# A change to a kernel

A Trainium2 kernel in raw Bass. Each change is traced through the code before it is run; then its result is given, and at the end why.

## The inputs

From the reference program:

~~~python
D_MODEL = 2048
BATCH = 1
SEQ = 512
DEPTH = 1
D_M = D_MODEL
N_M_HEADS = 8
M_V_DIM = D_M // N_M_HEADS
M_QK_DIM = M_V_DIM // 2
D_QK = N_M_HEADS * M_QK_DIM
D_G = D_MODEL
N_G_HEADS = 8
G_DIM = D_G // N_G_HEADS
D_MIX = D_M + D_G
CHUNK = 128
CONV_W = 4
EPS = 1e-6
COL_SIZES = (D_QK, D_QK, D_M, D_M, D_M, N_M_HEADS, N_M_HEADS, D_G, D_G, D_G)
D_IN = sum(COL_SIZES)
_first_inputs = first_inputs
_narrow_inputs = first_inputs
DEPTH_2 = 2
N_META = 16
D_MIX_2 = D_MODEL
CONV_W_2 = D_MIX_2 // 4
CONV_K = 31
HEAD_DIM = 64
N_HEADS = (D_MIX_2 // 2) // HEAD_DIM
N_KV = 4
GROUP = N_HEADS // N_KV
ATT_W = N_HEADS * HEAD_DIM
KV_W = N_KV * HEAD_DIM
WINDOW = 128
BLOCK = 128
ROT_DIM = HEAD_DIM // 4
ROPE_THETA = 500000.0
LRU_W = D_MIX_2 // 4
LRU_HEADS = 8
LRU_HEAD_DIM = LRU_W // LRU_HEADS
LRU_CONV_K = 4
LRU_C = 8.0
IN_WIDTHS = (CONV_W_2, CONV_W_2, CONV_W_2,
             ATT_W, KV_W, KV_W, ATT_W,
             LRU_W, LRU_W)
IN_TOTAL = sum(IN_WIDTHS)
LN_EPS = 1e-5
def setup_inputs(seed=0):
    out = dict(first_inputs(seed))
    for name, value in second_inputs(seed + 1).items():
        if name != "x":
            out[name + "_2"] = value
    return out
def setup_inputs(seed=0):
    import zlib
    import numpy as np
    out = dict(_drawn_inputs(seed))
    spreads = {}
    factors = {'ln_in_g_2': 2.855,
     'conv_dw_b_2': 8.0,
     'conv_ln_g_2': 52.567,
     'conv_ln_b_2': 53.044,
     'conv_pw_b_2': 38.531,
     'attn_sinks_2': 47.819,
     'lru_conv_b_2': 7.919,
     'lru_ba_2': 196.26,
     'lru_bx_2': 64.0,
     'ln_in_b_2': 3.76}
    for name, (base, spread) in spreads.items():
        noise = np.random.default_rng([zlib.crc32(name.encode()), seed]).standard_normal(out[name].shape)
        drawn = base * np.exp(spread * noise) if base else spread * noise
        out[name] = __import__('jax').numpy.asarray(drawn.astype(out[name].dtype))
    for name, factor in factors.items():
        out[name] = (out[name] * factor).astype(out[name].dtype)
    return out
~~~

## The kernel

This version passes the check below. Parts that the changes do not touch are left out, as marked.

~~~python
from contextlib import ExitStack
import numpy as np
import concourse.bass as bass
from concourse import mybir
F32 = mybir.dt.float32
F32R = mybir.dt.float32r
ACT = mybir.ActivationFunctionType
ALU = mybir.AluOpType
AX = mybir.AxisListType
ds = bass.ds
P = 128
D = 2048
# ... lines 13 to 15 left out
H = 8
# ... lines 17 to 25 left out
NM = 16
L = NM + S
# ... lines 28 to 32 left out
HD = 64
PAIR = HD // 4 // 2
NKV = 4
GROUP = 4
NH = NKV * GROUP
BLK = 128
# ... lines 39 to 81 left out
REAL = slice(NM, L)
# ... lines 83 to 88 left out
K_MASK = K_MASK0 + NM + BLK
K_CAUS = K_MASK + NM + 2 * BLK
K_COS = K_CAUS + NM
K_SIN = K_COS + L
K_ALL = K_SIN + L
# ... lines 94 to 113 left out
def program(nc, a, out):
# ... lines 115 to 127 left out
    with ExitStack() as ctx:
# ... lines 129 to 133 left out
            def take(self, name, shape, dt=F32):
                size = 4
                for n in shape[1:]:
                    size *= n
                t = nc.alloc_sbuf_tensor_at(name, shape, dt, offset=self.at)
                self.at += (size + 31) // 32 * 32
                assert self.at <= limit, (name, self.at - limit)
                return t
        r0 = Region(base)
        ps = Banks(ctx.enter_context(nc.psum_tensor("ps", [P, 8, 512], F32)))
# ... lines 144 to 147 left out
        ROWS_AT, SLOTS_AT = 64, 128
# ... lines 149 to 154 left out
        r0.at = wl_at + 64 + 4 * 4 * 256 * 4
        raw_at = r0.at
        raw = r0.take("w_raw", [P, 4, 4, 256])
        whb = nc.alloc_sbuf_tensor_at("w_high_blocks", [P, 4, KH, P], F32R, offset=placed(wh_at, SLOTS_AT))
        wlb = nc.alloc_sbuf_tensor_at("w_low_blocks", [P, 4, KH, P], F32R, offset=placed(wl_at, SLOTS_AT))
        wr = nc.alloc_sbuf_tensor_at("w_raw_blocks", [P, 4, KH, P], F32, offset=raw_at)
        ident = r0.take("ident", [P, P])
        ones = r0.take("ones", [P, P])
        tri_at = r0.at
# ... lines 164 to 167 left out
        at = r0.take("a_t", [P, ST, H])
        big = placed(r0.at, ROWS_AT)
        x1_at = [placed(at_, ROWS_AT) for at_ in (xh_at, xl_at)]
        assert all(v + KT * S * 4 <= at_ + KT * L * 4 for v, at_ in zip(x1_at, (xh_at, xl_at)))
        xh1 = nc.alloc_sbuf_tensor_at("x_high_rows", [P, KT, S], F32R, offset=x1_at[0])
        xl1 = nc.alloc_sbuf_tensor_at("x_low_rows", [P, KT, S], F32R, offset=x1_at[1])
        xs = nc.alloc_sbuf_tensor_at("x_scaled", [P, ST, D], F32, offset=big)
        ym_at = big + KT * S * 4
        xn = nc.alloc_sbuf_tensor_at("x_natural", [P, ST, D], F32, offset=ym_at)
# ... lines 177 to 180 left out
        yst = nc.alloc_sbuf_tensor_at("y_stage", [P, KT, S], F32, offset=big)
        acc = nc.alloc_sbuf_tensor_at("acc", [P, KT, S], F32, offset=ym_at)
        BLOCK = KH * SH * 4
        rx_ = Region(big)
        sblk, sf = {}, {}
        for n, name in ((B_S2, "s2"), (B_S1, "s1"), (B_S3, "s3")):
            hi_ = rx_.take(name + "_high", [P, KH, SH], F32R)
            sf[n] = nc.alloc_sbuf_tensor_at(name + "_sum", [P, KH, SH], F32, offset=rx_.at)
# ... lines 189 to 196 left out
        rg = Region(big + 2 * BLOCK)
# ... lines 198 to 204 left out
        assert rg.at <= big + 4 * BLOCK
        ws = nc.alloc_sbuf_tensor_at("w_spatial_natural", [P, H, P], F32, offset=big + 4 * BLOCK)
        rs = Region(big + 6 * BLOCK)
# ... lines 208 to 210 left out
        shared = rs.at
# ... lines 212 to 216 left out
        vf_at = rb.at
        vg = rb.take("v_gelu", [P, ST, DV])
        vgf = nc.alloc_sbuf_tensor_at("v_gelu_feature_major", [P, 2, S], F32, offset=vf_at)
        ug = rb.take("u_gelu", [P, 2, S])
        zg = rb.take("z_silu_g", [P, 2, S])
        s4_at = rb.at
        vn = rb.take("v_normed", [P, ST, DV])
        s4f = nc.alloc_sbuf_tensor_at("s4_sum", [P, KH, SH], F32, offset=s4_at)
# ... lines 225 to 230 left out
        assert rc.at <= work
# ... lines 232 to 235 left out
        zz_at = rc.at
        zz = rc.take("z_silu_m", [P, 2, S])
        vf = nc.alloc_sbuf_tensor_at("v_feature_major", [P, 2, S], F32, offset=zz_at)
        bc = rc.take("gate_bc", [P, 2, S])
        pj_at = rc.at
        pj = rc.take("p_tiles", [P, 5 * 256])
        sq = nc.alloc_sbuf_tensor_at("square", [P, 2, S], F32, offset=pj_at)
# ... lines 243 to 247 left out
        r2 = Region(big)
        res = r2.take("residual", [P, KT, L])
        y2_at = r2.at
        y2 = r2.take("y_layer", [P, KT, L])
        work2 = r2.at
        rr = Region(big)
        qrw = rr.take("q_roped", [P, 2, L])
        krw = rr.take("k_roped", [P, 2, L])
        v2_at = rr.at
        v2 = rr.take("v_tokens", [P, 3, L])
# ... lines 258 to 264 stand in the diff
        kshape = rr.take("shape_constants", [P, K_ALL - K_MASK])
        mas = kshape[:, 0:K_CAUS - K_MASK]
        mca = kshape[:, K_CAUS - K_MASK:K_COS - K_MASK]
        cos = kshape[:, K_COS - K_MASK:K_SIN - K_MASK]
        sin = kshape[:, K_SIN - K_MASK:K_ALL - K_MASK]
        assert rr.at <= y2_at, rr.at - y2_at
        chi = nc.alloc_sbuf_tensor_at("c_high", [P, CT, L], F32R, offset=big)
        clo = nc.alloc_sbuf_tensor_at("c_low", [P, CT, L], F32R, offset=big + CT * L * 4)
        cgt = nc.alloc_sbuf_tensor_at("c_gate_silu", [P, CT, L], F32, offset=big + 2 * CT * L * 4)
        rw = Region(work2)
        P1, PW = 2 * NM + BLK, 2 * NM + BLK + 3 * (NM + 2 * BLK)
        pb = rw.take("p_block", [P, 2, PW])
        pts = (pt0, rw.take("p_transposed_odd", [P, 7 * BLK]))
        agt = rw.take("a_gate_silu", [P, 2, L])
        cra = rw.take("c_raw", [P, TAPS - 1 + L])
        t1 = rw.take("tmp1", [P, L])
        rx = rw.take("rx_raw", [P, RTAPS + L])
        cacc = rw.take("c_partial", [P, L])
# ... lines 283 to 295 stand in the diff
        pq_g = nc.alloc_sbuf_tensor_at("product_copy_out", [P, SH], F32, offset=S3G + 2 * BLOCK + KH * P * 4)
        u2_g = nc.alloc_sbuf_tensor_at("partial_copy_out", [P, SH], F32, offset=S3G + 2 * BLOCK + KH * P * 4 + SH * 4)
        assert S3G + 2 * BLOCK + KH * P * 4 + 2 * SH * 4 <= limit
        sf_g = {n: nc.alloc_sbuf_tensor_at(f"out_sum{n}", [P, KH, SH], F32, offset=o)
                for n, o in ((B_S3, S3G + BLOCK), (B_S2, ym_at + 2 * BLOCK), (B_S1, ym_at + 3 * BLOCK), (B_S4, rn.at))}
        sblk_g = dict(sblk)
        sblk_g[B_S3] = (nc.alloc_sbuf_tensor_at("out_s3_high", [P, KH, SH], F32R, offset=S3G),
                        nc.alloc_sbuf_tensor_at("out_s3_low", [P, KH, SH], F32R, offset=S3G + BLOCK))
        mnat = nc.alloc_sbuf_tensor_at("meta_natural", [NM, D], F32, offset=rn.at)
# ... lines 305 to 313 left out
        csq = nc.alloc_sbuf_tensor_at("c_square", [P, CT, L], F32, offset=big + 3 * CT * L * 4)
        gbc = nc.alloc_sbuf_tensor_at("out_scale_bc", [P, D], F32, offset=ro.at + L * 4)
        bbc = nc.alloc_sbuf_tensor_at("out_bias_bc", [P, D], F32, offset=ro.at + L * 4 + D * 4)
        assert ro.at + L * 4 + 2 * D * 4 <= rn.at
        rn.at = (rn.at + 31) // 32 * 32
# ... lines 319 to 324 left out
        wh2 = nc.alloc_sbuf_tensor_at("w_high_last", [P, 4, 4, 256], F32R, offset=big)
        wl2 = nc.alloc_sbuf_tensor_at("w_low_last", [P, 4, 4, 256], F32R, offset=big + 4 * 4 * 256 * 4)
        assert 2 * 4 * 4 * 256 * 4 <= KT * L * 4
        htok = nc.alloc_sbuf_tensor_at("h_tokens", [P, ST, D], F32, offset=y2_at)
        def sem(name):
            return ctx.enter_context(nc.semaphore(name))
# ... lines 331 to 367 left out
        res_out = sem("res_out")
        c_last, sq_last = sem("c_last"), sem("sq_last")
        res_in = [sem(f"res_in{c}") for c in range(4)]
# ... lines 371 to 378 stand in the diff
        pt_done, pt_evac, pv_done, o_taken = sem("pt_done"), sem("pt_evac"), sem("pv_done"), sem("o_taken")
        c_taken, rw_in, r_conved, r_mm, r_act, r_act2, r_w, r_sqrt, lru_done, pads_ok = (
            sem("c_taken"), sem("rw_in"), sem("r_conved"), sem("r_mm"), sem("r_act"), sem("r_act2"), sem("r_w"), sem("r_sqrt"),
# ... lines 382 to 413 left out
        def _(sp):
# ... lines 415 to 444 left out
            with sp.Fori(PLAIN + 1, H) as h:
                for n, c in enumerate((C_VG, C_U, C_ZG)):
                    load_blocks(S_SGU + 3 * h - 3 * PLAIN + n, c + DV * h, c + DV * h + P)
            with sp.Fori(0, H) as h:
# ... lines 449 to 474 left out
            with sp.Fori(1, 8) as d:
# ... lines 476 to 505 left out
        def _(pool):
# ... lines 507 to 572 left out
            for l in range(LAYERS):
                real = l + 1 == LAYERS
                cc = REAL if real else slice(0, L)
# ... lines 576 to 580 left out
                with pool.Fori(0, NKV) as g:
                    pool.wait_ge(r_mm, 2 * NKV * l + 2 * g)
# ... lines 583 to 587 left out
                    G = NKV * l + g
# ... lines 589 to 591 left out
                    def normed(i):
# ... lines 593 to 598 left out
                        pool.tensor_tensor(p, p, small[:, 36:37].broadcast_to([P, NM + BLK]), ALU.mult).then_inc(p_first, 1)
# ... lines 600 to 626 left out
                if not real:
                    pool.wait_ge(r_conved, NKV * (l + 1))
                    parameters(l + 1)
            pool.wait_ge(lru_done, NKV * LAYERS)
# ... lines 631 to 633 left out
        def _(pe):
# ... lines 635 to 867 left out
            def norm_mean(n, q):
                c = span(n)[q]
                bank = ps[:, 4 + q, 0:c.stop - c.start]
                pe.wait_ge(ln_local, 2 * n + q + 1)
                pe.matmul(bank, early[:], dif[:, c], start=True, stop=False)
                for d in range(EARLY, KT):
                    last = pe.matmul(bank, ones[:], res[:, d, c], start=False, stop=(d == KT - 1))
                last.then_inc(ln_mean, 1)
            def norm_var(n, q):
                c = span(n)[q]
                w = c.stop - c.start
                bank = ps[:, 6 + q, 0:w]
                if n == 0:
                    pe.wait_ge(sq_last, last_squares(n, q) - LAST)
                    for d in range(LAST):
                        pe.matmul(bank, ones[:], fsq[:, d, H0 - w:H0], start=(d == 0), stop=False)
                pe.wait_ge(ln_m2, 2 * n + q + 1)
                pe.matmul(bank, ones[:], dsqs[:, c], start=(n > 0), stop=False)
                pe.wait_ge(sq_last, last_squares(n, q))
                for d in range(LAST):
                    last = pe.matmul(bank, ones[:], csl[:, d, 0:w], start=False, stop=(d == LAST - 1))
                last.then_inc(ln_mm, 1)
            def product(U, m, bank, tok, fill=None, end=None, hook=None):
                dst = ps[:, bank, 0:tok.stop - tok.start]
# ... lines 892 to 931 left out
            with pe.Fori(1, 6) as d:
                unit(U_OUT_M + d, 2 * KT, tok=slice(NM, L))
            finish(0, U_OUT_M + 6, 2 * KT, (slice(NM, H0), COLS[1]))
            def sum_features(src, n, bank, parts):
                for d in range(n):
                    for q, c in enumerate(parts):
                        last = pe.matmul(ps[:, bank + q, 0:c.stop - c.start], ones[:], src(d)[:, c],
                                         start=(d == 0), stop=(d == n - 1))
                return last
            for l in range(LAYERS):
# ... lines 942 to 961 left out
                unit(U + O_GRP, fill, wide=True, real=(real, real))
                def group(g, ending=None):
                    V = U + O_GRP + 4 * g
# ... lines 965 to 975 stand in the diff
                                pe.wait_ge(mo_ready, 2 * G)
# ... lines 977 to 987 stand in the diff
                            pe.wait_ge((p_first, p_ready)[n], A + i + 1)
                        pe.wait_ge(pt_evac, 4 * A + 4 * i + n)
                        if n == 1 and i == 2 and not real:
                            meta_queries(0)
                        c0 = NM if n == 0 else P1 + (n - 1) * (NM + 2 * BLK)
                        pe.transpose(ps[:, 6, 0:BLK], pb[:, i % 2, c0:c0 + BLK], ident[:])
                        if n > 0:
                            pe.transpose(ps[:, 6, BLK:2 * BLK], pb[:, i % 2, c0 + NM:c0 + NM + BLK], ident[:])
                            c0 += BLK
                        last = pe.transpose(ps[:, 6, 2 * BLK:3 * BLK], pb[:, i % 2, c0 + NM:c0 + NM + BLK], ident[:])
                        if n == 0 and not real:
                            last = pe.matmul(ps[:, 6, 3 * BLK:3 * BLK + NM], pb[:, i % 2, 0:BLK], ident[:, 0:NM],
                                             start=True, stop=True)
                        last.then_inc(pt_done, 1)
                    def meta_queries(c):
                        y = y2[:, ds(Y_ATT + 2 * g + c, 1), S:S + NM].squeeze(1)
                        return pe.matmul(ps[:, 6, 3 * BLK + 2 * NM:3 * BLK + 3 * NM], vm[:], y, start=True, stop=True)
                    def value_pair(c):
                        pe.wait_ge(o_taken, 2 * G + c)
                        if c == 0:
                            pe.wait_ge(vz_ready, G + 1)
                        pe.wait_ge(pt_evac, 4 * A + 8 * c + 8)
                        for b in range(ST):
                            e = min(b + 2, ST)
                            for h in range(2):
                                pe.matmul(ps[h * HD:(h + 1) * HD, 7, b * BLK:e * BLK], vz[:, b, :],
                                          pts[h][:, 2 * b * BLK:(b + e) * BLK], start=(b == 0),
# ... lines 1015 to 1026 left out
                    def recur(t):
                        if t == 0:
                            pe.wait_ge(r_conved, G + 1)
                            pe.wait_ge(rw_in, 64 * (G + 1))
                            pe.wait_ge(s_taken, 4 * A + 18)
                        else:
                            pe.wait_ge(r_act, 2 * G + 1)
# ... lines 1034 to 1054 left out
                def c_mean(n):
                    if n != 6:
                        return
                    pe.wait_ge(r_act, 2 * NKV * (l + 1))
                    pe.wait_ge(o_taken, 2 * NKV * (l + 1))
                    pe.wait_ge(c_taken, NKV * (l + 1))
                    if not real:
                        pe.wait_ge(mo_ready, 2 * NKV * (l + 1))
# ... lines 1063 to 1066 left out
                for g in range(NKV - 1):
                    group(g)
                group(NKV - 1, c_mean)
# ... lines 1070 to 1085 left out
                if not real:
                    with pe.Fori(0, 6) as d:
# ... lines 1088 to 1141 left out
        def _(act):
            passed_blocks = landed_blocks = 0
            def high(U, j):
# ... lines 1145 to 1147 left out
                act.activation(wh[:, j], raw[:, j], ACT.Copy).then_inc(hi_ready, 1)
# ... lines 1149 to 1153 left out
            def take(U, m, dst, src, fn=ACT.Copy, **kw):
                passed(U, m)
                act.activation(dst, src, fn, **kw).then_inc(evac, 1)
# ... lines 1157 to 1159 left out
            def gate_high(j):
                act.wait_ge(raw_full[j], 32)
                act.activation(wh[:, j, :, 0:2 * GW], raw[:, j, :, 0:2 * GW], ACT.Copy).then_inc(hi_ready, 1)
# ... lines 1163 to 1183 left out
            act.activation(par[:, 1, 0:ROWS1], ps[:, 1, 0:ROWS1], ACT.Copy).then_inc(par_ok, 1)
# ... lines 1185 to 1202 left out
            def high_block(s, i, slot, free):
# ... lines 1204 to 1212 left out
                act.activation(whb[:, slot], weight(s, i), ACT.Copy).then_inc(hi_ready, 1)
            def keep_p1(s, banks):
                act.wait_ge(piece_used, done(s, B_A11))
                act.wait_ge(c22, s + 1)
                act.activation(pq_at(s)[:], ps[:, banks[0], 0:SH], ACT.Copy).then_inc(pq_ok, 1)
            def keep_u2(s, banks):
                act.wait_ge(piece_used, done(s, B_S2))
                act.wait_ge(c12, s + 1)
                act.activation(u2_at(s)[:], ps[:, banks[0], 0:SH], ACT.Copy).then_inc(u2_ok, 1)
            def keep_q5(s, banks):
                act.wait_ge(piece_used, done(s, B_S1))
                act.wait_ge(c11, s + 2)
                act.activation(pq_at(s)[:], ps[:, banks[2], 0:SH], ACT.Copy).then_inc(pq_ok, 1)
# ... lines 1226 to 1234 left out
            def split_high(n, src, blocks=sblk):
                for q in range(2):
                    k = slice(4 * q, 4 * q + 4)
                    act.activation(blocks[n][0][:, k, :], src[:, k, :], ACT.Copy).then_inc(s_high, 1)
            act.sem_inc(c21, 1)
            for h in range(PLAIN):
# ... lines 1241 to 1276 left out
                if h == 0:
# ... lines 1278 to 1282 left out
                    act.activation(at[:].rearrange("p i h -> p (i h)"), ps[:, 7, 0:ST * H], ACT.Copy, scale=-1.0).then_inc(at_ok, 1)
# ... lines 1284 to 1310 left out
            def fill_piece(j, src, to, x=xh):
                for k in (4 * j, 4 * j + 2):
                    act.activation(x[:, k:k + 2, to], src[:, k:k + 2, :], ACT.Copy).then_inc(xh_done, 2)
# ... lines 1314 to 1465 left out
            def norm_mean(n, q):
                act.wait_ge(ln_mean, 2 * n + q + 1)
                c = span(n)[q]
                act.activation(mub[:, c], ps[:, 4 + q, 0:c.stop - c.start], ACT.Copy, scale=1.0 / D).then_inc(mu_ok, 1)
# ... lines 1470 to 1487 left out
            def finish(n, U, base, t, toks, K):
# ... lines 1489 to 1492 left out
                def part(s, V):
                    act.wait_ge(tmp_used, base + s + 1)
                    bank = (0, 2, 1, 3, 0, 2, 1, 3)[s]
                    take(V, s % 2, t[:, s % 2, 0:w[s // 4]], ps[:, bank, 0:w[s // 4]])
# ... lines 1497 to 1500 left out
                for m in range(2):
                    act.wait_ge(tmp_used, base + 2 + m + 1)
                    act.wait_ge(half_done, 2 * n + m + 1)
                    act.activation(t[:, m, 0:w[0]], ps[:, 1 + 2 * m, 0:w[0]], ACT.Copy).then_inc(half_evac, 1)
# ... lines 1505 to 1538 left out
            for l in range(LAYERS):
# ... lines 1540 to 1542 left out
                cc = REAL if real else slice(0, L)
                norm_mean(l, 1)
                square_last(l, 1)
                take(U + O_K, 0, krw[:, 0, COLS[0]], ps[:, 0, 0:H0])
# ... lines 1547 to 1551 left out
                take(U + O_K, 1, krw[:, 1, COLS[0]], ps[:, 2, 0:H0])
# ... lines 1553 to 1557 left out
                act.activation(v2[:, 0:2, 0:256], ps[:, 1, :].rearrange("p (b n) -> p b n", b=2), ACT.Copy)
# ... lines 1559 to 1564 left out
                take(U + O_K2, 0, krw[:, 0, COLS[1]], ps[:, 1, 0:L - H0])
                for j in range(4):
                    high(U + O_GRP, j)
                take(U + O_K2, 1, krw[:, 1, COLS[1]], ps[:, 2, 0:L - H0])
                act.wait_ge(zeros_ok, l + 1)
# ... lines 1570 to 1576 stand in the diff
                act.drain()
                act.activation(small[:, 41:45], plr(PL_LAM, CT), ACT.Abs)
                act.drain()
                act.activation(small[:, 41:45], small[:, 41:45], ACT.Exp, scale=-1.0).then_inc(lam_exp, 1)
# ... lines 1581 to 1585 left out
                def group(gp, s):
                    g = 2 * gp + s
                    V = U + O_GRP + 4 * g
                    G = NKV * l + g
# ... lines 1590 to 1596 stand in the diff
                            last = act.activation(z[:, e, 0:NM], k[:, 0:NM], ACT.Copy)
                        return last
                    def values():
                        act.wait_ge(pv_done, A)
                        for q in range(2):
                            act.activation(vz[:, 2 * q:2 * q + 2, :], v2[:, 1:3, ds(H0 * q + HD * g, HD)], ACT.Copy)
                        v = v2[0:NM, 0, ds(HD * g, HD)]
                        act.activation(vm[0:NM, 0:HD], v, ACT.Copy)
                        act.activation(vm[32:32 + NM, HD:2 * HD], v, ACT.Copy).then_inc(vz_ready, 1)
                    def exps(i):
                        act.wait_ge(att_max, A + i + 1)
                        w = NM + 2 * BLK
# ... lines 1609 to 1617 left out
                    def turned(i, n):
# ... lines 1619 to 1621 left out
                        if n == 0:
                            if i >= 2:
                                act.wait_ge(pv_done, A + i - 1)
                            if not real:
                                act.activation(y[:, S:S + NM], ps[0:NM, 6, 3 * BLK:3 * BLK + NM], ACT.Copy)
                        if n == 1 and i == 2 and not real:
                            meta_out(0)
                        act.activation(y[:, n * BLK:(n + 1) * BLK], ps[0:NM, 6, 0:BLK], ACT.Copy)
                        if n == 0:
                            act.activation(pts[i % 2][:, 0:BLK], ps[:, 6, 2 * BLK:3 * BLK], ACT.Copy).then_inc(pt_evac, 1)
                        else:
                            act.activation(pts[i % 2][:, (2 * n - 1) * BLK:(2 * n + 1) * BLK], ps[:, 6, BLK:3 * BLK], ACT.Copy)\
                               .then_inc(pt_evac, 1)
                    def meta_out(c):
                        act.wait_ge(o_taken, 2 * G + c)
                        act.activation(mo[:], ps[:, 6, 3 * BLK + 2 * NM:3 * BLK + 3 * NM], ACT.Copy).then_inc(mo_ready, 1)
                    def gate(t, dst, b):
                        act.wait_ge(r_mm, 2 * G + t + 1)
                        act.activation(two(dst), halves(4), ACT.Sigmoid, bias=pl[:, 1, ds(b - P + g, 1)]).then_inc(r_act, 1)
                    def swap_pairs(t):
# ... lines 1642 to 1648 stand in the diff
                    high(V + 1, 0)
# ... lines 1650 to 1660 stand in the diff
                    high(V + 2, 1)
                    high(V + 2, 2)
                    exps(0)
                    act.wait_ge(o_taken, 2 * G)
# ... lines 1665 to 1670 left out
                    act.wait_ge(c_gated, G + 1)
# ... lines 1672 to 1697 left out
                    act.wait_ge(c_part, G + 1)
# ... lines 1699 to 1709 left out
                    act.wait_ge(r_w, G + 1)
                    act.activation(rth[:], rth[:], ACT.Sqrt).then_inc(r_sqrt, 1)
                for gp in range(NKV // 2):
                    group(gp, 0)
                    group(gp, 1)
                act.wait_ge(lru_done, NKV * (l + 1))
# ... lines 1716 to 1719 left out
                for d in range(CT):
                    act.wait_ge(cn_c, CT * l + d + 1)
                    act.activation(csq[:, d, cc], y2[:, Y_CONV + d, cc], ACT.Square).then_inc(cn_sq, 1)
# ... lines 1723 to 1728 left out
                for d in range(CT):
                    act.wait_ge(cn_t, CT * l + d + 1)
                    act.activation(y2[:, Y_CONV + d, cc], y2[:, Y_CONV + d, cc], ACT.Silu, bias=pl[:, 1, PL_CLB - P + d:PL_CLB - P + d + 1])
                    act.drain()
                    act.activation(chi[:, d, cc], y2[:, Y_CONV + d, cc], ACT.Copy).then_inc(cn_hi, 1)
                take(C + 1, 0, cols(cgt[:, 2, :]), banks(0), ACT.Silu)
                for j in range(4):
                    high(C + 2, j)
                    if j < 3:
                        fill_piece(j, y2[:, :, cc], cc)
# ... lines 1739 to 1750 left out
                for t in range(CT):
                    act.wait_ge(y_conv, CT * l + t + 1)
                    act.activation(xh[:, Y_CONV + t, cc], y2[:, Y_CONV + t, cc], ACT.Copy).then_inc(xh_done, 1)
# ... lines 1754 to 1767 left out
            def residual_tokens(n):
                act.wait_ge(ht_done, n + 1)
                for e in range(2):
                    k = 2 * OUT_ORDER[n] + e
                    act.activation(htok[:, :, k * P:(k + 1) * P], ps[:, 4 + 2 * (n % 2) + e, :].rearrange("p (i n) -> p i n", i=ST),
                                   ACT.Copy, scale=ALPHA).then_inc(ht_evac, 1)
# ... lines 1774 to 1780 left out
            for j in range(4):
                act.wait_ge(raw_full[j], 32 * W + landed_blocks + 32)
                act.activation(wh2[:, j], raw[:, j], ACT.Copy).then_inc(hi_ready, 1)
# ... lines 1784 to 1788 left out
        def _(dve):
            passed_blocks = 0
            def low(U, j):
                dve.wait_ge(hi_ready, 4 * U + passed_blocks + j + 1)
                dve.tensor_tensor(wl[:, j], raw[:, j], f(wh[:, j]), ALU.subtract).then_inc(lo_ready, 1)
            def lows(U, js=range(4)):
                for j in js:
                    low(U, j)
# ... lines 1797 to 1837 left out
            for j in range(4):
                dve.wait_ge(hi_ready, j + 1)
                dve.tensor_tensor(wl[:, j, :, 0:2 * GW], raw[:, j, :, 0:2 * GW], f(wh[:, j, :, 0:2 * GW]), ALU.subtract).then_inc(lo_ready, 1)
            dve.wait_ge(par_ok, 1)
            for d in range(KT):
                dve.wait_ge(xh_done, d + 1)
                dve.scalar_tensor_tensor(xl1[:, d, :], ps[:, 2 + d % 6, :], par[:, 0, PR_NORM + d:PR_NORM + d + 1],
                                         f(xh1[:, d, :]), ALU.mult, ALU.subtract).then_inc(x_ready, 1)
# ... lines 1846 to 1864 left out
            def low_block(s, i, slot):
                dve.wait_ge(hi_ready, done(s, i))
                dve.tensor_tensor(wlb[:, slot], weight(s, i), f(whb[:, slot]), ALU.subtract).then_inc(lo_ready, 1)
# ... lines 1868 to 1872 left out
            def sum_3(s):
                dve.drain()
                dve.wait_ge(raw_full[3], landed(s))
                dve.scalar_tensor_tensor(w12, w12, -1.0, w22, ALU.mult, ALU.subtract).then_inc(w_summed, 1)
# ... lines 1877 to 1886 left out
            def out_22(s, banks, dst):
                dve.wait_ge(pq_ok, 2 * s + 2)
                dve.wait_ge(piece_used, done(s, B_S3))
                dve.tensor_tensor(dst, pq_at(s)[:], ps[:, banks[0], 0:SH], ALU.subtract).then_inc(c22, 1)
            def out_12(s, banks, dst):
                dve.wait_ge(u2_ok, s + 1)
                dve.wait_ge(piece_used, done(s, B_S4))
                dve.tensor_tensor(dst, ps[:, banks[2], 0:SH], u2_at(s)[:], ALU.subtract).then_inc(c12, 1)
# ... lines 1895 to 1937 left out
            def split_low(n, src, first, blocks=sblk):
                for q in range(2):
                    k = slice(4 * q, 4 * q + 4)
                    dve.wait_ge(s_high, first + q + 1)
                    dve.tensor_tensor(blocks[n][1][:, k, :], src[:, k, :], f(blocks[n][0][:, k, :]), ALU.subtract).then_inc(s_low, 1)
# ... lines 1943 to 2182 left out
            def norm_tiles(n, q, split, beside):
                c = span(n)[q]
                for d in range(KT + 2 if split else KT):
# ... lines 2186 to 2191 left out
                    if split and d >= 2:
                        e = d - 2
                        dve.wait_ge(xh_done, (3 + 3 * n + q) * KT + e + 1)
                        dve.tensor_tensor(xl[:, e, c], y2[:, e, c], f(xh[:, e, c]), ALU.subtract).then_inc(x_ready, 1)
# ... lines 2196 to 2251 left out
            for n, a_, b_, op in ((B_S3, yst[:, K1, T2], yst[:, K1, T1], ALU.subtract), (B_S2, sf_g[B_S3], yst[:, K2, T2], ALU.subtract),
                                  (B_S1, yst[:, K1, T2], yst[:, K2, T2], ALU.subtract), (B_S4, sf_g[B_S2], yst[:, K2, T1], ALU.add)):
# ... lines 2254 to 2260 left out
            for d in range(PLAIN_G):
                U = U_OUT_G + d
                if d + 1 < PLAIN_G:
                    lows(U + 1)
# ... lines 2265 to 2278 left out
            for e in range(8 - PLAIN_G):
# ... lines 2280 to 2300 left out
                low(U_OUT_M, 0)
                out_22(s, banks, tmp[:, 1, SH:S])
                low(U_OUT_M, 1)
                out_12(s, banks, tmp[:, 1, 0:SH])
                for j in range(4):
                    fill_piece(j, yst, slice(NM, L), 2 * KT)
                    if j == 1:
                        low(U_OUT_M, 2)
                        low(U_OUT_M, 3)
# ... lines 2310 to 2330 left out
            lows(U_OUT_M + 1)
# ... lines 2332 to 2334 left out
            with dve.Fori(1, 5) as d:
                lows(U_OUT_M + d + 1)
                for m in range(2):
                    add_m(d, m)
            lows(U_OUT_M + 6)
# ... lines 2340 to 2348 left out
            for l in range(LAYERS):
                U = U_LAYER + N_LAYER * l
                real = l + 1 == LAYERS
                cols, banks = shape_of(real)
                cc = REAL if real else slice(0, L)
                dve.drain()
                dve.memset(small[:, 59:60], LN_EPS)
# ... lines 2356 to 2363 stand in the diff
                lows(U + O_GRP)
                dve.wait_ge(lam_exp, l + 1)
                z, w, q, p = small[:, 41:45], small[:, 45:49], small[:, 49:53], small[:, 53:57]
                log1p(w, q, p, z)
                dve.tensor_scalar(z, plr(PL_LAM, CT), -1.0, 0.0, ALU.mult, ALU.max)
                dve.drain()
                dve.scalar_tensor_tensor(z, p, 2.0, z, ALU.mult, ALU.add)
                dve.drain()
# ... lines 2372 to 2378 stand in the diff
                    k = krw[:, m, :]
                    dve.drain()
                    dve.tensor_tensor(t1[:], swap[:, m, :], sin, ALU.mult)
# ... lines 2382 to 2388 stand in the diff
                    W3 = NM + 2 * BLK
                    ns = ST if real else ST + 1
                    def scored(i, n):
                        dve.wait_ge(s_done, 4 * A + 4 * i + n + 1)
                        w = W3 if n else NM + BLK
                        c0 = P1 + (n - 1) * W3 if n else NM
                        ins = dve.scalar_tensor_tensor(pb[:, i % 2, c0:c0 + w], ps[:, 4 + n % 2, 0:w],
                                                       float(HD) ** -0.5, mas if n else ma0[:], ALU.mult, ALU.add)
                        if n == 0 and not real:
                            ins = dve.scalar_tensor_tensor(pb[:, i % 2, 0:NM], ps[:, 4, 160:160 + NM],
                                                           float(HD) ** -0.5, mca, ALU.mult, ALU.add)
# ... lines 2400 to 2414 left out
                    def taps(a0, a1):
                        dve.drain()
                        if a0 == PTAPS:
                            dve.wait_ge(c_gated, G + 1)
                        for j in range(a0, a1):
                            wj = pl[:, 0, ds(CT * j + g, 1)]
                            tap = cra[:, j + cc.start:j + cc.stop]
                            if j == PTAPS:
                                dve.tensor_scalar(cacc[:, cc], tap, wj, pl[:, 0, ds(PL_DWB + g, 1)], ALU.mult, ALU.add)
                            else:
                                dve.scalar_tensor_tensor(cacc[:, cc], tap, wj, cacc[:, cc], ALU.mult, ALU.add)
                            dve.drain()
                    def attended(c):
                        dve.wait_ge(pv_done, A + 2 * c + 2)
                        if not real:
                            dve.wait_ge(mo_ready, 2 * G + c + 1)
                        dve.wait_ge(evac, 2 * (V + 2) + c + 1)
                        y = y2[:, ds(Y_ATT + 2 * g + c, 1), :].squeeze(1)
                        ins = dve.tensor_tensor(y[:, NM:L], ps[:, 7, :], agt[:, c, NM:L], ALU.mult)
                        if not real:
# ... lines 2435 to 2450 stand in the diff
                    scored(0, 2)
                    low(V + 2, 1)
                    scored(0, 3)
                    low(V + 2, 2)
                    scored(1, 0)
                    summed(0)
                    low(V + 2, 3)
# ... lines 2458 to 2466 left out
                    low(V + 3, 0)
                    scored(2, 2)
                    low(V + 3, 1)
                    taps(13, 14)
                    scored(2, 3)
                    low(V + 3, 2)
                    scored(3, 0)
                    summed(2)
                    low(V + 3, 3)
# ... lines 2476 to 2492 left out
                    low(V + 4, 0)
                    taps(17, 18)
                    low(V + 4, 1)
                    taps(18, 19)
                    low(V + 4, 2)
                    taps(19, 20)
                    low(V + 4, 3)
# ... lines 2500 to 2502 left out
                    dve.wait_ge(c_part, G + 1)
                    ct = y2[:, ds(Y_CONV + g, 1), :].squeeze(1)
                    dve.tensor_tensor(ct[:, cc], ct[:, cc], cacc[:, cc], ALU.add).then_inc(c_taken, 1)
                    dve.wait_ge(r_act2, G + 1)
# ... lines 2507 to 2512 left out
                    dve.wait_ge(r_sqrt, G + 1)
# ... lines 2514 to 2518 left out
                    dve.tensor_tensor(rgx[:, cc], rth[:, cc], rgs[:, cc], ALU.mult).then_inc(lru_done, 1)
                C = U + O_CG
                yc = lambda d: y2[:, Y_CONV + d, cc]
                yw = lambda d: y2[:, Y_CONV + d, :]
                dve.drain()
                lows(C + 1, range(3))
# ... lines 2525 to 2527 left out
                low(C + 1, 3)
                dve.wait_ge(cn_rt, l + 1)
                dve.reciprocal(lrb[:, cc], lrb[:, cc])
                dve.drain()
                for d in range(CT):
                    dve.scalar_tensor_tensor(yc(d), yc(d), plc(PL_CLG + d), lrb[:, cc], ALU.mult, ALU.mult).then_inc(cn_t, 1)
                for d in range(CT):
                    dve.wait_ge(cn_hi, CT * l + d + 1)
                    dve.tensor_tensor(clo[:, d, cc], yc(d), f(chi[:, d, cc]), ALU.subtract).then_inc(c_ready, 1)
                for j in range(4):
                    low(C + 2, j)
                    if j < 3:
                        fill_piece(j, y2[:, :, cc], cc, (5 + 3 * l) * KT)
# ... lines 2541 to 2544 left out
                for t in range(CT):
# ... lines 2546 to 2548 left out
                    dve.tensor_tensor(yc(t), yc(t), cgt[:, t, cc], ALU.mult).then_inc(y_conv, 1)
                    low(W + 1, t)
                for t in range(CT):
                    dve.wait_ge(xh_done, (5 + 3 * l) * KT + Y_CONV + t + 1)
                    dve.tensor_tensor(xl[:, Y_CONV + t, cc], yc(t), f(xh[:, Y_CONV + t, cc]), ALU.subtract).then_inc(x_ready, 1)
# ... lines 2554 to 2576 left out
            def add_tokens(n, i0, i1, d, e):
                w = slice(256 * d, 256 * (d + e))
                bank = ps[:, n, 0:256 * e * (i1 - i0)].rearrange("p (i n) -> p i n", i=i1 - i0)
# ... lines 2580 to 2594 left out
            for j in range(4):
                dve.wait_ge(hi_ready, 4 * W + passed_blocks + j + 1)
                dve.tensor_tensor(wl2[:, j], raw[:, j], f(wh2[:, j]), ALU.subtract).then_inc(lo_ready, 1)
# ... lines 2598 to 2615 left out
def shape_constants():
# ... lines 2617 to 2622 left out
    own = np.where(i[None, :] <= i[:, None], np.float32(0), neg)
# ... lines 2624 to 2654 left out
~~~

## The check

Each version is built for the chip and then run in the instruction-level simulator with its race detector on. The run must end, and the outputs must be finite and agree with the reference within bounds. A version can fail by a data race, a semaphore race, a deadlock, NaN or inf, wrong values, a read of memory that it has not written, or a refusal by the build. The simulator fills memory that was never written with NaN and refuses most reads of bytes that still belong to an earlier tile.

## Change 1, to the kernel above

~~~diff
--- before.py
+++ after.py
@@ -258,7 +258,7 @@
         hole = v2_at + NKV * HD * 4
         mo = nc.alloc_sbuf_tensor_at("meta_out", [P, NM], F32, offset=hole)
         vm = nc.alloc_sbuf_tensor_at("v_meta_pair", [P, P], F32, offset=hole + NM * 4)
-        kz = rr.take("k_zero_padded", [P, 2, 3, NM + 2 * BLK])
+        ks = rr.take("k_high_low", [P, 2, 3, NM + 2 * BLK], F32R)
         vz = rr.take("v_group", [P, ST, HD])
         pt0 = rr.take("p_transposed_even", [P, 7 * BLK])
         shape_at = rr.at
@@ -283,13 +283,17 @@
         wa = nc.alloc_sbuf_tensor_at("w_a_diag", [P, P], F32, offset=tri_at)
         wx = rw.take("w_x_diag", [P, P])
         ma0 = rw.take("first_mask", [P, NM + BLK])
+        swap_at = rw.at
         swap = rw.take("swapped_pairs", [P, 2, L])
+        qst = (nc.alloc_sbuf_tensor_at("q_even_heads", [P, 2, L], F32R, offset=big),
+               nc.alloc_sbuf_tensor_at("q_odd_heads", [P, 2, L], F32R, offset=swap_at))
         assert rw.at <= limit
         assert L * 4 <= PW * 4 and 3 * L * 4 <= 2 * PW * 4
         rcv = nc.alloc_sbuf_tensor_at("r_conv", [P, L], F32, offset=work2)
         rga = nc.alloc_sbuf_tensor_at("r_gate_a", [P, L], F32, offset=work2 + L * 4)
         rth = nc.alloc_sbuf_tensor_at("r_tanh", [P, L], F32, offset=work2 + 2 * L * 4)
         rgs = t1
+        roped = (t1, cacc)
         rn = Region(ro.at)
         S3G = big + 77824
         wt_g = nc.alloc_sbuf_tensor_at("w_sum_out", [P, KH, P], F32, offset=S3G + 2 * BLOCK)
@@ -371,8 +375,9 @@
         shape_in, pl_in, pl_tr, pl_ok, sink_in = (
             sem("shape_in"), sem("pl_in"), sem("pl_tr"), sem("pl_ok"), sem("sink_in"))
         rope_done, k_roped = sem("rope_done"), sem("k_roped")
-        q_swapped, k_swapped = (sem("q_swapped0"), sem("q_swapped1")), sem("k_swapped")
-        kz_ready, vz_ready, mo_ready = sem("kz_ready"), sem("vz_ready"), sem("mo_ready")
+        stack_high, stack_low = sem("stack_high"), sem("stack_low")
+        pairs_swapped = sem("pairs_swapped0"), sem("pairs_swapped1")
+        vz_ready, mo_ready = sem("vz_ready"), sem("mo_ready")
         p_first = sem("p_first")
         s_done, s_taken, att_max, att_exp, p_ready = (
             sem("s_done"), sem("s_taken"), sem("att_max"), sem("att_exp"), sem("p_ready"))
@@ -965,11 +970,11 @@
                     G = NKV * l + g
                     A = NH * l + GROUP * g
                     def score(i, n):
-                        q = qrw[:, i // 2, :]
+                        q = qst[i % 2][:, i // 2, :]
                         bank = 4 + n % 2
+                        if n == 0 and i % 2 == 0:
+                            pe.wait_ge(stack_low, 3 * G + i // 2 + 2)
                         if n == 0 and i == 0:
-                            pe.wait_ge(rope_done, 2 * G + 2)
-                            pe.wait_ge(kz_ready, G + 1)
                             pe.wait_ge(pl_ok, l + 1)
                             pe.wait_ge(r_act, 2 * G)
                             if not real:
@@ -977,11 +982,13 @@
                         pe.wait_ge(s_taken, 4 * A + 4 * i + n + 1)
                         tq = NM + n * BLK
                         w = NM + (2 if n else 1) * BLK
-                        last = pe.matmul(ps[:, bank, 0:w], q[:, tq:tq + BLK], kz[:, i % 2, max(n - 1, 0), 0:w],
-                                         start=True, stop=True)
+                        for m in range(2):
+                            last = pe.matmul(ps[:, bank, 0:w], q[:, tq:tq + BLK], ks[:, m, max(n - 1, 0), 0:w],
+                                             start=(m == 0), stop=(m == 1))
                         if n == 0 and not real:
-                            last = pe.matmul(ps[:, bank, 160:160 + NM], q[:, 0:BLK], kz[:, i % 2, 0, 0:NM],
-                                             start=True, stop=True)
+                            for m in range(2):
+                                last = pe.matmul(ps[:, bank, 160:160 + NM], q[:, 0:BLK], ks[:, m, 0, 0:NM],
+                                                 start=(m == 0), stop=(m == 1))
                         last.then_inc(s_done, 1)
                     def turn(i, n):
                         if n < 2:
@@ -1570,7 +1577,7 @@
                 act.wait_ge(evac, 2 * (U + O_K2) + 2)
                 for o in (0, PAIR, HD, HD + PAIR):
                     d = o ^ PAIR
-                    act.dma_start(swap[d:d + PAIR, :, :], krw[o:o + PAIR, :, :]).then_inc(k_swapped, 16)
+                    act.dma_start(swap[d:d + PAIR, :, :], krw[o:o + PAIR, :, :]).then_inc(pairs_swapped[0], 16)
                 act.wait_ge(pl_tr, l + 1)
                 act.activation(pl[:, 0, :], ps[:, 4, 0:P], ACT.Copy)
                 act.activation(pl[:, 1, 0:ROWS_L2], ps[:, 5, 0:ROWS_L2], ACT.Copy).then_inc(pl_ok, 1)
@@ -1590,7 +1597,7 @@
                     A = NH * l + GROUP * g
                     def keys(h):
                         k = krw[s * HD:(s + 1) * HD, ds(gp, 1), :].squeeze(1)
-                        z = kz[h * HD:(h + 1) * HD, h]
+                        z = ks[h * HD:(h + 1) * HD, 0]
                         for e in range(3):
                             act.activation(z[:, e, NM:], k[:, NM + e * BLK:NM + (e + 2) * BLK], ACT.Copy)
                         for e in range(3):
@@ -1642,7 +1649,13 @@
                         act.wait_ge(evac, 2 * V + t + 1)
                         for o in (0, PAIR, HD, HD + PAIR):
                             d = o ^ PAIR
-                            act.dma_start(swap[d:d + PAIR, t, cc], qrw[o:o + PAIR, t, cc]).then_inc(q_swapped[t], 16)
+                            act.dma_start(swap[d:d + PAIR, t, cc], qrw[o:o + PAIR, t, cc]).then_inc(pairs_swapped[t], 16)
+                    def queries(t):
+                        act.wait_ge(rope_done, 2 * G + t + 1)
+                        for h in range(2):
+                            o = h * HD
+                            last = act.activation(qst[h][o:o + HD, t, cc], roped[t][o:o + HD, cc], ACT.Copy)
+                        last.then_inc(stack_high, 1)
                     act.wait_ge(s_done, 4 * A)
                     take(V, 0, cols(qrw[:, 0, :]), banks(0))
                     swap_pairs(0)
@@ -1650,11 +1663,13 @@
                     values()
                     high(V + 1, 1)
                     keys(0)
-                    keys(1).then_inc(kz_ready, 1)
+                    keys(1).then_inc(stack_high, 1)
                     high(V + 1, 2)
                     take(V, 1, cols(qrw[:, 1, :]), banks(2))
                     swap_pairs(1)
                     high(V + 1, 3)
+                    queries(0)
+                    queries(1)
                     act.wait_ge(c_taken, G)
                     take(V + 1, 0, two(cra[:, TAPS - 1:]), halves(0))
                     high(V + 2, 0)
@@ -2356,8 +2371,6 @@
                 dve.drain()
                 lows(U + O_K2)
                 dve.memset(cra[:, 0:TAPS - 1], 0.0)
-                dve.memset(kz[HD:P, 0], 0.0)
-                dve.memset(kz[0:HD, 1], 0.0)
                 dve.memset(vm[:], 0.0)
                 dve.memset(swap[:], 0.0)
                 dve.memset(rx[:, 0:RTAPS - 1], 0.0).then_inc(zeros_ok, 1)
@@ -2372,7 +2385,7 @@
                 dve.tensor_scalar(w, z, -8.0, None, ALU.mult)
                 dve.tensor_scalar(q, z, 8.0, None, ALU.mult)
                 dve.wait_ge(shape_in, 32 * (l + 1))
-                dve.wait_ge(k_swapped, 64 * (l + 1))
+                dve.wait_ge(pairs_swapped[0], 64 * (NKV * l + l + 1))
                 dve.wait_ge(sink_in, 16 * (l + 1))
                 dve.wait_ge(res_out, 32 * (l + 1))
                 for m in range(2):
@@ -2382,7 +2395,7 @@
                     dve.tensor_tensor(k, k, cos, ALU.mult)
                     dve.drain()
                     dve.tensor_tensor(k, k, t1[:], ALU.add).then_inc(k_roped, 1)
-                with dve.Fori(0, NKV) as g:
+                for g in range(NKV):
                     V = U + O_GRP + 4 * g
                     G = NKV * l + g
                     A = NH * l + GROUP * g
@@ -2435,16 +2448,41 @@
                             ins = dve.tensor_tensor(y[:, 0:NM], mo[:], agt[:, c, 0:NM], ALU.mult)
                         ins.then_inc(o_taken, 1)
                     def rope(t):
-                        q = qrw[:, t, :]
+                        q, r = qrw[:, t, :], roped[t]
                         dve.drain()
-                        dve.wait_ge(q_swapped[t], 64 * (G + 1))
-                        dve.tensor_tensor(t1[:, cc], swap[:, t, cc], sin[:, cc], ALU.mult)
+                        dve.wait_ge(pairs_swapped[t], 64 * (G + 1 + (l + 1 if t == 0 else 0)))
+                        dve.tensor_tensor(r[:, cc], swap[:, t, cc], sin[:, cc], ALU.mult)
                         dve.tensor_tensor(q[:, cc], q[:, cc], cos[:, cc], ALU.mult)
                         dve.drain()
-                        dve.tensor_tensor(q[:, cc], q[:, cc], t1[:, cc], ALU.add).then_inc(rope_done, 1)
-                    lows(V + 1)
+                        dve.tensor_tensor(r[:, cc], q[:, cc], r[:, cc], ALU.add).then_inc(rope_done, 1)
+                    def queries(t):
+                        dve.wait_ge(stack_high, 3 * G + t + 2)
+                        for h in range(2):
+                            o, d = h * HD, (1 - h) * HD
+                            last = dve.tensor_tensor(qst[h][d:d + HD, t, cc], roped[t][o:o + HD, cc],
+                                                     f(qst[h][o:o + HD, t, cc]), ALU.subtract)
+                        last.then_inc(stack_low, 1)
+                    def keys():
+                        dve.wait_ge(stack_high, 3 * G + 1)
+                        own = slice(g % 2 * HD, g % 2 * HD + HD)
+                        k = krw[own, g // 2, :]
+                        hi_k = ks[own, 0]
+                        for h in range(2):
+                            z = ks[h * HD:(h + 1) * HD, 1]
+                            for e in range(3):
+                                dve.tensor_tensor(z[:, e, NM:], k[:, NM + e * BLK:NM + (e + 2) * BLK], f(hi_k[:, e, NM:]), ALU.subtract)
+                            for e in range(3):
+                                last = dve.tensor_tensor(z[:, e, 0:NM], k[:, 0:NM], f(hi_k[:, e, 0:NM]), ALU.subtract)
+                        last.then_inc(stack_low, 1)
+                    low(V + 1, 0)
+                    low(V + 1, 1)
+                    keys()
+                    low(V + 1, 2)
+                    low(V + 1, 3)
                     rope(0)
                     rope(1)
+                    queries(0)
+                    queries(1)
                     scored(0, 0)
                     scored(0, 1)
                     low(V + 2, 0)
~~~

### Trace

1. Inventory of the hunks, in order.
   - `kz` becomes `ks`, F32R, same shape [P,2,3,272] and same place.
   - `qst[0]` is laid at `big` over `qrw`; `qst[1]` at `swap_at` over `swap`. `roped = (t1, cacc)`.
   - Semaphores: `q_swapped`, `k_swapped`, `kz_ready` go; `stack_high`, `stack_low`, `pairs_swapped[2]` come. Four replace four.
   - PE `score`: reads `qst[i % 2]` and `ks[:, m]`, two accumulating matmuls, waits on `stack_low`.
   - ACT: K swap DMAs count on `pairs_swapped[0]`; `keys` writes `ks[.., 0]`; new `queries(t)`.
   - DVE: two memsets removed; `Fori` becomes `range`; `rope` writes `roped[t]`; new `queries` and `keys`; `lows(V + 1)` is split.

2. Space and bytes. `ks` has `kz`'s size, and `qst[1]` is [P,2,528] of 4 bytes, exactly `swap`'s 4224. No region grows, so both limit asserts are unaffected. `swap_at` is `rw.at`, built from 32-byte-rounded steps, so 4-byte alignment follows.

3. Arithmetic. For h=0, rows 0:64 of `qst[0]` hold q high, and DVE puts q low in rows 64:128. For h=1 the halves exchange. `ks[:,0]` holds K high in both halves and `ks[:,1]` K low in both. The two matmuls give (qh+ql)·kh + (qh+ql)·kl, with K=128 contraction. This is the full product; the old zero padding is no longer needed.

4. Are all bytes of `ks` written, now that the memsets are gone? ACT `keys(h)` writes `z[:, e, NM:]` and `z[:, e, 0:NM]` for e=0..2 in both halves; DVE `keys` does so at index 1. For e=2 the source is columns 272:528, ending at L. `qst` is written over `cc`, which is 16:528 on the real layer, where PE reads from `tq = NM + n*BLK`, last 400:528. The read `q[:, 0:BLK]` stands under `not real`, where `cc` starts at 0. No unwritten byte is read.

5. `pairs_swapped[0]` counts. Each layer adds 64 for K and 4·64 for Q, or 320. K wait: l=0 gives 64, l=1 gives 64·6=384=320+64. Q wait at t=0: G=0,l=0 gives 128; G=3 gives 320; G=4,l=1 gives 64·7=448=320+128; G=7 gives 640. All match. `pairs_swapped[1]` gets 64·(G+1), also matching.

6. Could a Q swap's increments satisfy the K wait on the now shared semaphore? The Trainium skill page on DMA warns that two DMAs in flight on one semaphore can fill each other's count. Group 0's `swap_pairs(0)` must start after the K swap was consumed. Printed `keys` reads roped `krw` with no wait of its own, and the K rope reads `swap[:, m, :]`, the bytes `swap_pairs(0)` overwrites. A `k_roped` wait must precede both; its line lies in the omitted part before `group`. Between groups, `act.wait_ge(s_done, 4 * A)` precedes the next swap, and scores follow rope. The hidden line is named here rather than assumed beyond what those two reads require.

7. `stack_high` and `stack_low`. ACT increments in the order keys (3G+1), queries 0 (3G+2), queries 1 (3G+3). DVE waits for `3 * G + 1`, then `3 * G + t + 2`. DVE increments `stack_low` likewise; PE waits `3 * G + i // 2 + 2`, so i=0 needs 2 and i=2 needs 3. With G=7: 23 and 24, final 24. Each semaphore has one incrementing engine, in order.

8. Does writing `qst[0]` destroy `qrw` early? `rope(t)` reads the swap and `q`, then its last add increments `rope_done`; ACT waits `2 * G + t + 1` before writing `qst[0][0:64, t]` and `qst[1][64:128, t]`. DVE's lower halves come after `stack_high`, itself after `rope_done`. While ACT runs queries(0), DVE rope(1) touches only t=1 columns and `cacc`. The swap DMAs that read `qrw` were awaited in rope. This overlay is ordered.

9. Reuse in the next group. ACT waits `s_done` at 4·A = 16 per group before `take(V, 0, ...)` into `qrw`, before the swap DMAs, and before `keys`. PE's last score increments after both matmuls. DVE `keys` of group g+1 rewrites `ks[:,1]` after DVE has passed `scored(3, 3)`, whose wait is 4A+16. The overlay is free by then.

10. Rows of `swap` that no DMA rewrites now hold old query data in groups 1..3, where zeros stood. The DMAs fill only rows 0:16 and 64:80. `swap * sin` on the other rows is harmless only if `sin` is zero there; ROT_DIM is 16 of 64, so those dimensions pass through. The builder of `sin` is left out; the data are finite, and the layer's `memset(swap[:], 0.0)` still clears it before K.

11. `t1` and `cacc` as rope outputs. `rgs = t1` is used late in the group, past this group's scores, so after DVE's `queries`. `cacc` is first set at tap PTAPS, after `queries(1)` in DVE order, and ACT's reads of it ended before `stack_high` 3G+3. The previous group's printed use, `ct + cacc`, is on DVE, and `rope` starts with `dve.drain()`. Omitted lines could hold another reader.

12. PSUM. The pair covers columns 0:w with start then accumulate; the meta pair at 160:176 starts only afterwards. The skill's PSUM page says `first_mm` clears bits over the bank, not data; the first group is already complete, so its sums stay. `s_taken` still guards the bank.

13. Operands. DVE `queries` inputs both start at partition o; DVE `keys` inputs both start at `own`: 0 or 64. The two SBUF inputs share a quadrant; only the output differs. F32R outputs come from ACT copies and DVE subtracts, as for `wh` and `wl`, and `f(...)` gives the fp32 view.

14. Deadlock? DVE `keys` follows low(V+1,1); ACT has by then issued high(V+1,1), then keys. Rope(1) needs `swap_pairs(1)`, before high(V+1,3). ACT `queries(0)` needs rope(0), which follows low(V+1,3), which needs high(V+1,3), issued just before. PE's score needs `stack_low` but nothing ahead of it in ACT waits on scores of this group. No cycle appears. The unrolled g makes `krw[own, g // 2, :]` static.

15. Weighing: the counts, overlays and formula all hold on the printed lines. The riskiest access is ACT's write to `qst[0]` over live `qrw`, closed by `act.wait_ge(rope_done, 2 * G + t + 1)`. What remains is the unseen `sin` rows and unseen users of `cacc`. The forecast is a pass.

Verdict before the run: it passes the check (chance of passing: 83 in 100).

### Result

The version read memory that it had not written, or went out of bounds.

~~~text
RuntimeError: Attempt to read data for sbuf tensor swapped_pairs_139 (id: 96) accessed memory that's potentially conflicting with
  - q_odd_heads_141 (line 289, 
~~~

## Trying a fix

The message, cut after "line 289", refuses a read through `swapped_pairs` of bytes last written through `q_odd_heads`. Both start at `swap_at`. In a layer's first group the whole-tile `memset(swap[:], 0.0)` still covers what `rope(t)` reads. `queries` on ACT and DVE then fill all 128 rows of `qst[1]`. The next group's `swap_pairs` rewrites only rows 0:16 and 64:80, yet `swap[:, t, cc]` reads all rows. Laying `qst[1]` over `swap` set this off; step 10 saw the old rows but weighed only their values. A repair must make the other rows of `r` zero without reading `swap` there. Zeroing `swap` again would need ordering against the DMAs, so `rope` is the place. The K rope follows the memset and needs no change.

~~~diff
--- before.py
+++ after.py
@@ -2452,6 +2452,10 @@
                         dve.drain()
                         dve.wait_ge(pairs_swapped[t], 64 * (G + 1 + (l + 1 if t == 0 else 0)))
-                        dve.tensor_tensor(r[:, cc], swap[:, t, cc], sin[:, cc], ALU.mult)
+                        dve.memset(r[:, cc], 0.0)
                         dve.tensor_tensor(q[:, cc], q[:, cc], cos[:, cc], ALU.mult)
+                        dve.drain()
+                        for o in (0, HD):
+                            dve.tensor_tensor(r[o:o + 2 * PAIR, cc], swap[o:o + 2 * PAIR, t, cc],
+                                              sin[o:o + 2 * PAIR, cc], ALU.mult)
                         dve.drain()
                         dve.tensor_tensor(r[:, cc], q[:, cc], r[:, cc], ALU.add).then_inc(rope_done, 1)
~~~

`rope` now reads only the 32 rows that the awaited DMAs wrote, over the same columns `cc`. The other rows of `r` are zero, as the product with the cleared `swap` was before the overlay. The added drain orders the memset before the products; no count or size changes. Remaining risks are an unseen user of `t1` or `cacc`, a hidden later race, and a refusal check that tracks rows more coarsely than bytes. Chance of passing: 81 in 100.

The patched version passed the check.

The run confirms that the fault is cured for the check (not run on a chip): `rope` now reads `swap` only on its DMA-written rows. "A repair must make the other rows of `r` zero without reading `swap` there" is too strong, since an ordered refill of those rows would also do. The patch gives up no part of the change; it adds a memset, a drain and a second product per `rope`.

## Why change 1 failed

The deciding rule comes from the stated check: most reads of bytes that still belong to another tensor, this `tensor_tensor` read among them, are refused, whatever value they hold. Before the change no printed line wrote a second tensor over `swap` between that memset and the ropes of the layer's groups. The layer's `memset(swap[:], 0.0)` had written all its rows under its own name, and the swap DMAs wrote only under that name.

On a chip. Only the checker objects to this; by the code and the pages no harm to the result on a chip follows (not run).

On a chip. Only the checker objects to this; by the code and the pages no harm to the result on a chip follows (not run).

The trace in hindsight. Step 10 reached the place and dismissed it. It stated that the rows which no DMA rewrites "now hold old query data" and then asked only whether `sin` makes them harmless. It did not ask under which name they had been written. The two allocations at `swap_at`, the writes of `queries` to all rows of `qst[1]`, the few rows that the swap DMAs rewrite and the full-height read `swap[:, t, cc]` were together enough to show the refusal.

Step 4 holds for `ks` and `qst`, the tensors it checks, but it leaves out `swap`, whose bytes are written, though under another name. Step 15 is false where it says that the overlays "all hold on the printed lines", and it ranked another access as the riskiest. The `qrw` and `qst[0]` overlay is safe because `take` refills every row over the columns read; the `swap` overlay has no such refill. The patched version instead narrows the read to the rows that are refilled.

The counts in steps 5 and 7 recount correctly.

To carry over. When a change lays a second tensor over a buffer that is only partly rewritten on each trip, compare the rows written under the reading name since the overlay's last write with the rows read. Harmless values do not answer a check on who owns the bytes.
